# A change to a kernel

A Trainium2 kernel in raw Bass. Each change is traced through the code before it is run; then its result is given, and at the end why.

## The inputs

From the reference program:

~~~python
D_MODEL = 1024
BATCH = 1
SEQ = 512
DEPTH = 2
NORM_EPS = 1e-6
NEG_INF = -1e30
A_HEADS = 8
A_HEAD_DIM = 64
A_WIDTH = A_HEADS * A_HEAD_DIM
A_BRANCHES = ((128, 1), (512, 4), (2048, 16))
ATTN_BLOCK = 128
ROPE_THETA = 500000.0
ROPE_DIM = A_HEAD_DIM // 4
B_WIDTH = D_MODEL - A_WIDTH
CONV_WIDTH = 31
C_HEADS = 4
C_QK_DIM = 256
C_V_DIM = 512
C_QK_WIDTH = C_HEADS * C_QK_DIM
C_V_WIDTH = C_HEADS * C_V_DIM
RET_CHUNK = 128
RET_ROT_THETA = 10000.0
MOE_GROUPS = 4
MOE_EXPERTS_PER_GROUP = 8
MOE_EXPERTS = MOE_GROUPS * MOE_EXPERTS_PER_GROUP
MOE_TOP_K = 2
EXPERT_HIDDEN = 512
MOE_BLOCK = 128
EVEN_IN_WIDTH = 3 * A_WIDTH + 2 * B_WIDTH
ODD_IN_WIDTH = 2 * C_QK_WIDTH + 2 * C_V_WIDTH
N_EVEN = (DEPTH + 1) // 2
N_ODD = DEPTH // 2
kernel_name = 'hybrid_dilated_conv_retention_hmoe'
F32 = jnp.float32
_drawn_inputs = setup_inputs
def setup_inputs(seed: int = 0) -> dict:
    key = jax.random.key(seed)
    ks = jax.random.split(key, 20)
    def nrm(k, shape, scale):
        return jax.random.normal(k, shape, F32) * scale
    return {
        'x': nrm(ks[0], (BATCH, SEQ, D_MODEL), 1.0),
        'mix_norm': 1.0 + nrm(ks[1], (DEPTH, D_MODEL), 0.02),
        'ffn_norm': 1.0 + nrm(ks[2], (DEPTH, D_MODEL), 0.02),
        'final_norm': 1.0 + nrm(ks[3], (D_MODEL,), 0.02),
        'even_w_in': nrm(ks[4], (N_EVEN, D_MODEL, EVEN_IN_WIDTH), D_MODEL ** -0.5),
        'even_w_out': nrm(ks[5], (N_EVEN, A_WIDTH + B_WIDTH, D_MODEL), (A_WIDTH + B_WIDTH) ** -0.5),
        'conv_w': nrm(ks[6], (N_EVEN, CONV_WIDTH, B_WIDTH), CONV_WIDTH ** -0.5),
        'conv_b': nrm(ks[7], (N_EVEN, B_WIDTH), 0.02),
        'conv_norm_g': 1.0 + nrm(ks[8], (N_EVEN, B_WIDTH), 0.02),
        'conv_norm_b': nrm(ks[9], (N_EVEN, B_WIDTH), 0.02),
        'odd_w_in': nrm(ks[10], (N_ODD, D_MODEL, ODD_IN_WIDTH), D_MODEL ** -0.5),
        'odd_w_out': nrm(ks[11], (N_ODD, C_V_WIDTH, D_MODEL), C_V_WIDTH ** -0.5),
        'router_w1': nrm(ks[12], (DEPTH, D_MODEL, MOE_GROUPS), D_MODEL ** -0.5),
        'router_b1': nrm(ks[13], (DEPTH, MOE_GROUPS), 0.01),
        'router_w2': nrm(ks[14], (DEPTH, D_MODEL, MOE_EXPERTS), D_MODEL ** -0.5),
        'router_b2': nrm(ks[15], (DEPTH, MOE_EXPERTS), 0.01),
        'expert_w_gate': nrm(ks[16], (DEPTH, MOE_EXPERTS, D_MODEL, EXPERT_HIDDEN), D_MODEL ** -0.5),
        'expert_w_up': nrm(ks[17], (DEPTH, MOE_EXPERTS, D_MODEL, EXPERT_HIDDEN), D_MODEL ** -0.5),
        'expert_w_down': nrm(ks[18], (DEPTH, MOE_EXPERTS, EXPERT_HIDDEN, D_MODEL), EXPERT_HIDDEN ** -0.5),
    }
def setup_inputs(seed=0):
    import zlib
    import numpy as np
    out = dict(_drawn_inputs(seed))
    spreads = {}
    factors = {'final_norm': 9.008, 'router_b1': 4.78, 'router_b2': 2.847}
    for name, (base, spread) in spreads.items():
        noise = np.random.default_rng([zlib.crc32(name.encode()), seed]).standard_normal(out[name].shape)
        drawn = base * np.exp(spread * noise) if base else spread * noise
        out[name] = __import__('jax').numpy.asarray(drawn.astype(out[name].dtype))
    for name, factor in factors.items():
        out[name] = (out[name] * factor).astype(out[name].dtype)
    return out
~~~

## The kernel

This version passes the check below. Parts that the changes do not touch are left out, as marked.

~~~python
from contextlib import ExitStack
import numpy as np
import concourse.bass as bass
from concourse import mybir
F32 = mybir.dt.float32
F32R = mybir.dt.float32r
U32 = mybir.dt.uint32
BF16 = mybir.dt.bfloat16
ALU = mybir.AluOpType
ACT = mybir.ActivationFunctionType
AX = mybir.AxisListType
P = 128
SEQ, DM, DEPTH = 512, 1024, 2
TILES = SEQ // P
KC = DM // P
# ... lines 16 to 28 left out
GROUPS, PER_GROUP = 4, 8
EXPERTS = GROUPS * PER_GROUP
HID = 512
HC = HID // P
# ... lines 33 to 39 stand in the diff
AHEAD = 3
TURN_LAG, VALUE_LAG = 2, 3
TURN_HEAD = 6
ST_AT = [0, 4 * P, 7 * P, 9 * P]
SLOTS = 3
BLOCK = 4096
HALF = BLOCK // 2
FIRST = 64
SLOT_AT = [0] + list(range(FIRST, SEQ - P, P)) + [SEQ - P]
SLOT_TILES = len(SLOT_AT)
ARENA = 55168
EMPTY = 4096.0
# ... lines 52 to 57 stand in the diff
BLOCKS = ([("gate", 0), ("up", 0)] +
          [block for e in range(1, STEPS) for block in (("gate", e), ("down", e - 1), ("up", e))] + [("down", STEPS - 1)])
BLOCK_AT = {block: n for n, block in enumerate(BLOCKS)}
SUM_BANKS = (1, 7)
SUMS = [(e, e + 1) for e in range(0, BIG, 2)] + [(BIG,)] + [(e, e + 1) for e in range(BIG + 1, STEPS - 3, 2)]
SUM_IN_STEP = {steps[-1] + 2: n for n, steps in enumerate(SUMS)}
LAST = tuple(range(SUMS[-1][-1] + 1, STEPS))
IN_PSUM = (2, 3)
def shape_constants():
    p = np.arange(P)
    ident = np.eye(P, dtype=np.float32)
    ones = np.ones((P, P), np.float32)
    before = (p[:, None] < p[None, :]).astype(np.float32)
# ... lines 71 to 115 left out
    def plan(self, name, bank=None):
# ... lines 117 to 121 left out
    def at(self, *name):
        return self.jobs[name]
    def place_of(self, *name):
        return self.order.index(self.jobs[name][0])
def plan_banks():
    b = Banks()
    def norm(n, layer=None):
# ... lines 129 to 180 left out
    b.before_experts = [list(b.uses)]
# ... lines 182 to 224 left out
def trunk_kernel(nc, x, even_w_in, even_w_out, odd_w_in, odd_w_out, expert_w_gate, expert_w_up, expert_w_down,
                 gains, conv_w, conv_p, router_w, router_b, c_square, c_tab_a, c_tab_r, c_slot, c_small, out):
    banks = plan_banks()
# ... lines 228 to 240 left out
    with ExitStack() as ctx:
        def sem(name):
            return ctx.enter_context(nc.semaphore(name))
        psum = ctx.enter_context(nc.psum_tensor("psum", [P, 8, 512], F32))
        base = (nc.sbuf_base + 31) // 32 * 32
        ctx.enter_context(nc.sbuf_tensor("arena", [P, ARENA + 8], F32))
        top = [0]
        def place(name, shape, dt=F32, at=None):
            size = int(np.prod(shape[1:])) // (2 if dt == BF16 else 1)
            if at is None:
                at, top[0] = top[0], top[0] + (size + 7) // 8 * 8
            assert at + size <= ARENA, name
            return nc.alloc_sbuf_tensor_at(name, shape, dt, offset=base + 4 * at)[tuple([slice(None)] * len(shape))]
# ... lines 254 to 262 left out
        xs = place("xs", [P, TILES * DM])
# ... lines 264 to 267 left out
        slot_no = place("slot_no", [P, SEQ])
# ... lines 269 to 279 left out
        shared = top[0]
# ... lines 281 to 312 left out
        x_e = place("x_e", [P, 2, DM], at=shared)
# ... lines 314 to 322 left out
        rows = place("rows", [P, TOPK * TILES, EXPERTS], F32R)
        both = place("both", [P, TILES, EXPERTS], BF16)
        count_w = place("count_w", [P, 2, P], BF16)
        rt = place("rt", [P, 1072])
        junk = [place("junk_first", [P, DM], at=shared), place("junk", [P, DM], at=shared + 12800)]
        in_uT = place("in_uT", [P, BLOCK], at=uT_at)
        token_at = uT_at + BLOCK
# ... lines 330 to 336 stand in the diff
        in_pair = [place(f"in_pair{b}", [P, BLOCK], at=pair_at[b]) for b in range(2)]
        ring = [[raw[1], raw[2], free_a, raw[0], in_pair[1], free_b, in_pair[0], in_uT, xs],
                [raw[2], raw[0], free_a, raw[1], in_uT, free_b, in_pair[0], in_pair[1], xs]]
        over_w = [raw[0], in_pair[1], free_b]
        over_xT = raw[2][:, 0:KC * P].rearrange("p (j t) -> p j t", j=KC)
        over_hT = raw[2][:, KC * P:(KC + HC) * P].rearrange("p (j t) -> p j t", j=HC)
        over_x = raw[2][:, 2 * DM:3 * DM]
        over_y = raw[2][:, 3 * DM:4 * DM]
# ... lines 345 to 368 left out
        fine = [take(32).rearrange("p (q n) -> p q n", q=TILES) for _ in range(TOPK)]
        prod = take(TOPK * TILES * EXPERTS)
        prod_all = prod[:, 0:SLOT_TILES * EXPERTS]
        chosen_all = take(TOPK * TILES * EXPERTS).rearrange("p (k q n) -> p k q n", k=TOPK, q=TILES)
        chosen_k = [chosen_all[:, k] for k in range(TOPK)]
        table = take(SLOT_TILES * EXPERTS)
        in_slot = table[:, EXPERTS:3 * EXPERTS].rearrange("p (k n) -> p k n", k=2)
# ... lines 376 to 381 stand in the diff
        cos_a, sin_a, bias_a = tab_a[:, 0], tab_a[:, 1], tab_a[:, 2]
        bank_full = [sem(f"bank_full{b}") for b in range(8)]
        bank_free = [sem(f"bank_free{b}") for b in range(8)]
        landed = [sem(f"landed{s}") for s in range(SLOTS)]
        ring_landed = [[sem(f"ring_landed{s}_{half}") for half in range(2)] for s in range(RING)]
# ... lines 387 to 420 left out
        class MoePass:
            def __init__(self, tag, over_pass=False):
# ... lines 423 to 430 left out
                if over_pass:
# ... lines 432 to 440 left out
                    self.table = sem(f"{tag}_table")
                    self.go = sem(f"{tag}_go")
                self.gathered = [sem(f"{tag}_gathered{b}") for b in range(buffers)]
                self.xT_psum = sem(f"{tag}_xT_psum")
                self.xT_ok = sem(f"{tag}_xT_ok")
# ... lines 446 to 452 left out
        main = MoePass("m")
# ... lines 454 to 458 left out
        index_ok = sem("index_ok")
        lists_read = sem("lists_read")
        reduced = sem("reduced")
        chosen = sem("chosen")
        placed = sem("placed")
        set_ok = sem("set_ok")
# ... lines 465 to 470 stand in the diff
        o_in = odd_w_in[0].rearrange("(p j) n -> p j n", j=KC)
        o_out = odd_w_out[0].rearrange("(h j p) n -> p h j n", h=R_HEADS, p=P)
        wg_dram = expert_w_gate.rearrange("l e (p j) n -> l e p (j n)", j=KC)
        wu_dram = expert_w_up.rearrange("l e (p j) n -> l e p (j n)", j=KC)
        wd_dram = expert_w_down.rearrange("l e (j p) n -> l e p j n", j=HC)
# ... lines 476 to 481 left out
        def half_of(n, half, by_columns):
            if by_columns:
                return raw[n % SLOTS].rearrange("p (j c n) -> p c j n", j=HC, c=2)[:, half]
# ... lines 485 to 488 left out
            return w[:, :].rearrange("p (j n) -> p j n", j=j)
        def rows_in_step(e):
            return P if e == BIG else FIRST
# ... lines 492 to 498 stand in the diff
        def sums_before(layer, e):
            n = next((n for n, steps in enumerate(SUMS) if e in steps), len(SUMS))
            return TILES * (layer * len(SUMS) + n)
        def sum_no(layer, n, q):
            return TILES * (layer * len(SUMS) + n) + q
        def ring_at(layer, n):
            return 16 * (layer * len(range(n % RING, 3 * STEPS, RING)) + n // RING + 1)
# ... lines 506 to 510 left out
        def copied(eng, *name):
            b, u, _ = banks.at(*name)
            eng.wait_ge(bank_free[b], u + 1)
        def last_product(n):
# ... lines 515 to 521 left out
            bank, _, full = banks.at(*name)
# ... lines 523 to 528 left out
        def half_used(n, half):
# ... lines 530 to 533 left out
            bank, _, full = banks.at("out1", odd_blocks[n - first_odd][1], 0, 3)
            return bank_full[bank], full
        def split_hi(act, n, halves=(0, 1)):
# ... lines 537 to 541 left out
            for half in halves:
                if n == first_odd:
                    act.wait_ge(*((main.down_psum, STEPS - 3) if half == 0 else (main.up_psum, STEPS)))
                elif n:
                    act.wait_ge(*half_used(n - 1, half))
                nc.scalar.activation(part(w_hi[half]), half_of(n, half, by_columns), ACT.Copy).then_inc(hi_ok[half], 1)
# ... lines 548 to 554 left out
        def _(sp):
            m = main
            def freed(n):
                if n == first_odd:
                    sp.wait_ge(m.down_psum, STEPS - 2)
                elif n == first_odd + 1:
                    sp.wait_ge(m.up_psum, STEPS - 1)
                elif n == first_odd + 2:
                    sp.wait_ge(m.down_psum, STEPS - 1)
                elif n >= SLOTS:
                    sp.wait_ge(lo_ok[1], n - SLOTS + 1)
            def fill(n, parts):
                freed(n)
                for dst, src in parts:
                    sp.dma_start(dst, src).then_inc(landed[n % SLOTS], 16)
            def blocked(n):
                return raw[n % SLOTS].rearrange("p (j n) -> p j n", j=KC)
            for q in range(TILES):
                sp.dma_start(h[:, q], x_dram[:, q]).then_inc(rows_in[q], 16)
            for b in even_blocks:
# ... lines 575 to 579 left out
                elif n < 2:
                    value, gate_at = 3 * A_WIDTH + n * 256, 3 * A_WIDTH + B_WIDTH + n * 256
                    if not n:
                        for dst, src in ((slice(0, 256), gate_at), (slice(256, 512), value)):
                            sp.dma_start(blocked(n)[:, 0:4, dst], w_in[:, 0:4, src:src + 256]).then_inc(first_landed, 16)
# ... lines 585 to 588 left out
                    fill(n, [(blocked(n), w_in[:, :, c * 512:(c + 1) * 512])])
            def full_bank(*name):
                b, _, full = banks.at(*name)
                sp.wait_ge(bank_full[b], full)
# ... lines 593 to 599 stand in the diff
                    elif n in (2, 5):
                        sp.wait_ge(pv_done, TILES * A_HEADS)
                        sp.wait_ge(csum, 6)
                    elif n == 6:
                        sp.wait_ge(*half_used(first_odd - 1, 0))
                    else:
                        full_bank("out0", 1, TILES - 1)
                elif n in (0, 1, 3):
                    sp.wait_ge(lo_ok[1], n_dense - 2 + (0, 1, None, 2)[n])
# ... lines 609 to 617 left out
            def experts(layer):
                past = STEPS * layer
# ... lines 620 to 622 left out
                def expert(step):
                    if step < EARLY:
                        return step
                    if not spilled:
                        sp.wait_ge(index_ok, 2 * layer + 2)
# ... lines 628 to 634 left out
                for n, (kind, e) in enumerate(BLOCKS):
# ... lines 636 to 638 left out
                    else:
                        last_kind, last_e = BLOCKS[n - RING]
                        sp.wait_ge(used[last_kind], past + last_e + 1)
                    w = ring[layer][n % RING]
                    for half in range(2):
# ... lines 644 to 649 left out
                        sp.dma_start(dst, part_of).then_inc(ring_landed[n % RING][half], 16)
                if not layer:
                    odd_fill(odd_blocks[0])
                sp.wait_ge(spill_ok, layer + 1)
                most = sp.value_load(load[0:1, layer:layer + 1], min_val=0, max_val=SEQ)
                with sp.If(most > FIRST):
                    o = over[layer]
                    sp.wait_ge(o.zeroed, 1)
                    for k in range(TOPK):
                        for q in range(TILES):
                            sp.dma_start(y_rows[:, k, q], over_y).then_inc(o.cleared, 16)
                    for c in range(1, SLOT_TILES):
                        with sp.Fori(0, EXPERTS) as e:
                            sp.wait_ge(o.go, e + (EXPERTS * (c - 1) + 1))
                            for k, src in enumerate((wg_dram, wu_dram, wd_dram)):
                                dst = over_w[k] if k < 2 else chunks_of(over_w[k], HC)
                                sp.dma_start(dst, one(src, layer, e)).then_inc(over_landed[layer], 16)
                    sp.wait_ge(moe_done, layer + 1)
                    for q in range(TILES):
                        for k in range(TOPK):
                            sp.dma_start(y_back[k][q], y_rows[:, k, q]).then_inc(over_landed[layer], 16)
# ... lines 671 to 686 left out
            for q in range(TILES - 1):
                sp.wait_ge(xs_ready, 4 * TILES + q + 1)
                sp.dma_start(out_dram[:, q], xs[:, q * DM:(q + 1) * DM]).then_inc(out_sent, 16)
            for half in range(2):
                c = slice(half * 512, (half + 1) * 512)
                sp.wait_ge(xs_ready, 5 * TILES + half)
                sp.dma_start(out_dram[:, TILES - 1, c], xs[:, (TILES - 1) * DM:][:, c]).then_inc(out_sent, 16)
            sp.wait_ge(out_sent, 16 * (TILES + 1))
        @block.tensor
        def _(pe):
            def open_bank(*name):
                b, u, _ = banks.at(*name)
                if u:
                    pe.wait_ge(bank_free[b], u)
                return psum[:, b], bank_full[b]
# ... lines 702 to 713 left out
            def norm(n, layer=None):
# ... lines 715 to 730 left out
            def dense_half(n, half, names, x_hi, x_lo, channels_out, norm=None, tiles=None, ends=True, chunks=None):
                pe.wait_ge(lo_ok[half], n + 1)
                hi, lo = parts(half)
                for i in tiles or range(len(names)):
# ... lines 735 to 737 left out
                    else:
                        b, _, _ = banks.at(*name)
# ... lines 740 to 760 left out
            def warm(b, times):
                for _ in range(times):
                    nc.tensor.matmul(psum[:, b, 0:2 * P], ones, count_w.rearrange("p a t -> p (a t)"), start=True, stop=True)
            def transpose_tokens(m, src, r):
                for j in range(KC):
                    at = j * r
                    mm = nc.tensor.transpose(psum[:, at // 512, at % 512:at % 512 + r], src[0:r, j:DM:KC], ident[0:r, 0:r])
                mm.then_inc(m.xT_psum, 1)
# ... lines 769 to 812 left out
            def experts(layer):
                m, past = main, STEPS * layer
                dst, full = open_bank("pos", layer)
                pe.wait_ge(count_ok, layer + 1)
                warm(banks.at("pos", layer)[0], WARM[0])
                pe.wait_ge(chosen, layer + 1)
                for q in range(TILES):
                    for t in range(q + 1):
                        nc.tensor.matmul(dst[:, q * EXPERTS:(q + 1) * EXPERTS], before if t == q else ones, both[:, t],
                                         start=(t == 0), stop=(t == q))
                for t in range(TILES):
# ... lines 824 to 851 stand in the diff
                        pe.wait_ge(ring_landed[n % RING][half], ring_at(layer, n))
                    return chunks_of(ring[layer][n % RING], HC if kind == "down" else KC), ready
                def sum_tile(e, q):
                    if e not in SUM_IN_STEP:
# ... lines 856 to 859 left out
                    pe.wait_ge(m.y_lo_ok, past + SUMS[n][-1] + 1)
                    if at:
                        pe.wait_ge(m.added, at)
                    if e == BIG - 1:
                        pe.wait_ge(m.xT_ok, past + e + (q > 0) + 1)
                    for i, of in enumerate(SUMS[n]):
                        for y in (y_hi, y_lo):
                            for half in range(2):
                                r = slice(0, P) if of == BIG else slice(half * FIRST, (half + 1) * FIRST)
                                src = y[half] if of == BIG else y[of % 2][r]
                                mm = nc.tensor.matmul(psum[:, SUM_BANKS[half]], to_token[r, at % 2, i], src,
# ... lines 871 to 886 stand in the diff
                        transpose_tokens(m, x_e[:, (e + 1) % 2], rows_in_step(e + 1))
                    sum_tile(e, 1)
# ... lines 889 to 899 stand in the diff
            def down(layer, e, w, ready):
                m, past = main, STEPS * layer
                pe.wait_ge(m.hidT_ok, past + e + 1)
                if e >= 2:
                    pe.wait_ge(m.y_lo_ok, past + e - 1 + (e in (BIG, BIG + 1)))
# ... lines 905 to 908 left out
            def over_pass(layer):
                m = over[layer]
                pe.wait_ge(m.lists, 1)
                pe.wait_ge(main.y_lo_ok, STEPS * (layer + 1))
                pe.wait_ge(main.added, sum_no(layer, len(SUMS) - 1, TILES - 1) + 1)
# ... lines 914 to 918 left out
                mm.then_inc(m.table, 1)
                for c in range(1, SLOT_TILES):
                    with pe.Fori(0, EXPERTS) as e:
# ... lines 922 to 924 left out
                        pe.wait_ge(m.gathered[0], 16 * n)
                        transpose_tokens(m, over_x, P)
                        pe.wait_ge(m.xT_ok, n)
# ... lines 928 to 937 left out
            def last_sums(layer, last_down, spilled):
                m, past = main, STEPS * layer
                slot = [e % 2 for e in LAST[:-1]] + [2]
                def some(q, i):
                    for n, y in enumerate((y_hi[slot[i]], y_lo[slot[i]])):
                        for half in range(2):
                            b, _, _ = banks.at("last", layer, q, half)
# ... lines 945 to 949 left out
                def early(q):
                    if q == 0:
                        pe.wait_ge(m.last_token_ok, layer + 1)
                        pe.wait_ge(m.added, sum_no(layer, len(SUMS) - 1, TILES - 1) + 1)
                        pe.wait_ge(m.y_lo_ok, past + STEPS - 1)
                    for i in range(len(LAST) - 1):
                        some(q, i)
                def tokens(q):
                    for half in range(2):
                        b, _, _ = banks.at("last", layer, q, half)
# ... lines 960 to 975 left out
                pe.wait_ge(m.y_lo_ok, past + STEPS)
# ... lines 977 to 1038 left out
            for n in range(len(units) + VALUE_LAG):
# ... lines 1040 to 1054 left out
                if m >= 0:
                    q, hd = units[m]
                    if hd == 0:
                        o_dst, _ = open_bank("O", q)
# ... lines 1059 to 1174 left out
        def _(act):
            def bank(*name):
                b, _, full = banks.at(*name)
                act.wait_ge(bank_full[b], full)
                return psum[:, b], bank_free[b]
            def copy_rows(n, q, halves=(0, 1)):
                t = slice(q * P, (q + 1) * P)
                for half in (halves if n % 2 == 0 else (1,)):
                    src, free = bank("norm", n, q, half)
                    src = src.rearrange("p (c t) -> p c t", c=4)
                    if n % 2 == 0:
                        nc.scalar.activation(uT_hi[:, 4 * half:4 * half + 4, t], src, ACT.Copy).then_inc(norm_hi, 1)
                    else:
                        nc.scalar.activation(uT[:, 4 * half:4 * half + 4, t], src, ACT.Copy).then_inc(free, 1)
            def norm(n, tiles=range(TILES)):
                for q in tiles:
# ... lines 1191 to 1206 left out
                    nc.scalar.activation(stat[:, 8 + q:9 + q], stat[:, q:q + 1], ACT.Sqrt, bias=stat[:, 40:41],
                                         scale=1.0 / DM).then_inc(root, 1)
# ... lines 1209 to 1237 left out
            for c in range(4):
                src, free = bank("proj", "q", c)
                nc.scalar.activation(rawT[:, c], src, ACT.Copy).then_inc(free, 1)
            split_hi(act, 4)
            for c in range(4):
# ... lines 1243 to 1245 left out
                nc.scalar.activation(rawT[:, c], src, ACT.Copy).then_inc(free, 1)
# ... lines 1247 to 1257 left out
            for q in range(TILES):
                src, free = bank("v", q)
                nc.scalar.activation(v0[:, q], src, ACT.Copy).then_inc(free, 1)
            split_hi(act, 5, (1,))
            def turned(q):
                src, _ = bank("aT", q)
                nc.scalar.activation(cat_hi[:, 0:4, q * P:(q + 1) * P], src.rearrange("p (c t) -> p c t", c=4),
                                     ACT.Copy).then_inc(aT_hi, 1)
            def swish(c):
# ... lines 1267 to 1270 left out
                nc.scalar.activation(cat_hi[:, 4 + c], conv[:, 4 + c], ACT.Copy).then_inc(b_hi, 1)
            for n in range(2, len(units) + VALUE_LAG):
                m = n - TURN_LAG
                if 0 <= m < len(units):
# ... lines 1275 to 1279 left out
                    nc.scalar.activation(probT[:, m % 2, 0:w], src[:, 0:w], ACT.Copy).then_inc(free, 1)
# ... lines 1281 to 1299 left out
            def store_rows(layer):
                act.wait_ge(xs_ready, TILES * (2 * layer + 2))
                act.dma_start(xs_rows, xs[:, :].rearrange("p (q d) -> p q d", q=TILES)).then_inc(xs_stored, 16)
            def silu(m, n, wide):
                w = HID if wide else HID // 2
                act.wait_ge(m.gate_psum, n)
                nc.scalar.activation(silu_g[:, 0:w], psum[:, 2, 0:w], ACT.Silu).then_inc(m.silu_ok, 1)
# ... lines 1307 to 1311 left out
            def copy_y(m, n, free, dst, src):
                act.wait_ge(m.down_psum, n)
                act.wait_ge(m.y_free, free)
                nc.scalar.activation(dst, src, ACT.Copy).then_inc(m.y_act, 1)
            def keep_y(layer, e):
                act.wait_ge(main.down_psum, STEPS * layer + e + 1)
                if sums_before(layer, e):
                    act.wait_ge(main.summed, sums_before(layer, e))
# ... lines 1320 to 1325 left out
                ins.then_inc(main.y_hi_ok, 1)
            def moe(layer):
                m, past = main, STEPS * layer
                nc.scalar.activation(count_w, square[:, 1:3], ACT.Copy).then_inc(count_ok, 1)
                for q in range(TILES):
                    src, free = bank("logitsT", layer, q)
                    nc.scalar.activation(silu_g[0:NROUT, q * P:(q + 1) * P], src[0:NROUT, 0:P], ACT.Copy).then_inc(free, 1)
                act.wait_ge(reduced, 2 * layer + 1)
# ... lines 1334 to 1341 stand in the diff
                    if e:
                        if e >= 3:
                            act.wait_ge(m.down_psum, n - 3)
                        copy_hidden(m, n - 1, hidT[:, (e - 1) % 2], e - 1 == BIG)
# ... lines 1346 to 1378 left out
            def turned_y(hd):
                for q in range(TILES):
                    src, _ = bank("yT", hd, q)
                    nc.scalar.activation(yT_parts[hd][0][:, :, q * P:(q + 1) * P], src.rearrange("p (c t) -> p c t", c=4),
                                         ACT.Copy).then_inc(yT_hi_ok, 1)
            def hi(kind, hd, halves=(0, 1)):
                split_hi(act, block_no[("odd", kind, hd)], halves)
            def values(hd):
                for q in range(TILES):
                    src, free = bank("rv", hd, q)
                    nc.scalar.activation(v1[:, q], src, ACT.Copy).then_inc(free, 1)
# ... lines 1390 to 1424 left out
        def _(dve):
            V = nc.vector
            steps = [0]
            def link(ins):
                steps[0] += 1
                ins.then_inc(step, 1)
                dve.wait_ge(step, steps[0])
            def bank(*name):
                b, _, full = banks.at(*name)
                dve.wait_ge(bank_full[b], full)
                return psum[:, b], bank_free[b]
            def norm(n, q):
# ... lines 1437 to 1492 left out
            def rotate(which):
                for c in range(4):
# ... lines 1495 to 1502 left out
                    V.tensor_tensor(t, t, sm[:, n % 2], ALU.add).then_inc(rot_done, 1)
# ... lines 1504 to 1538 left out
            def summed(a, b, c, d, which):
                if which:
                    copied(dve, "cmean")
                V.tensor_tensor(crt, a, b, ALU.add).then_inc(csum, 1)
                V.tensor_tensor(crs, c, d, ALU.add).then_inc(csum, 1)
                dve.wait_ge(csum, 3 * which + 2)
                V.tensor_tensor(crt, crt, crs, ALU.add).then_inc(csum, 1)
# ... lines 1546 to 1549 left out
            for n in range(len(units) + VALUE_LAG + 2):
# ... lines 1551 to 1564 left out
                if 0 <= m < len(units) and m % A_HEADS == A_HEADS - 1:
                    q = units[m][0]
                    b, _, _ = banks.at("O", q)
                    dve.wait_ge(pv_done, m + 1)
                    V.tensor_tensor(a_out[:, q].rearrange("p (h d) -> p h d", h=A_HEADS),
                                    psum[:, b].rearrange("p (h d) -> p h d", h=A_HEADS),
                                    stat[:, 32:40].unsqueeze(2).broadcast_to([P, A_HEADS, A_DIM]), ALU.mult) \
                        .then_inc(bank_free[b], 1)
# ... lines 1573 to 1602 left out
            for half in range(2):
                if half:
                    split_lo(dve, 6, 1)
                for q in range(TILES):
                    src, free = bank("out0", half, q)
                    dst = h[:, q, half * 512:(half + 1) * 512]
                    V.tensor_tensor(dst, dst, src, ALU.add).then_inc(free, 1)
# ... lines 1610 to 1623 left out
            def route(layer):
                src, free = bank("logits", layer)
                V.tensor_tensor(logit, src[:, 0:TILES * NROUT].rearrange("p (q n) -> p q n", q=TILES),
                                br[:, layer].unsqueeze(1).broadcast_to([P, TILES, NROUT]), ALU.add).then_inc(free, 1)
# ... lines 1628 to 1630 left out
                V.tensor_tensor(diff1.rearrange("p (q g) -> p q g", q=TILES), group,
                                best.unsqueeze(2).broadcast_to([P, TILES, GROUPS]), ALU.subtract).then_inc(reduced, 1)
# ... lines 1633 to 1642 left out
                for k in range(TOPK):
                    ins = V.tensor_tensor(chosen_k[k].rearrange("p q (g e) -> p q g e", g=GROUPS),
                                          of_group.unsqueeze(3).broadcast_to(by_group),
                                          fine[k].unsqueeze(2).broadcast_to(by_group), ALU.mult)
                link(ins)
                V.tensor_tensor(both, chosen_k[0], chosen_k[1], ALU.add).then_inc(chosen, 1)
                for k in range(TOPK):
# ... lines 1650 to 1657 stand in the diff
                V.tensor_tensor(oh_first, slot_no[:, 0:P].unsqueeze(1).broadcast_to([P, TOPK * TILES, P]),
# ... lines 1659 to 1664 stand in the diff
                make_lists(0, 1, link, index_ok)
                dve.wait_ge(exp_done, 2 * layer + 2)
                link(V.tensor_reduce(gp, exps1.rearrange("p (q g) -> p q g", q=TILES), AX.X, ALU.add))
                link(V.tensor_scalar(pick, exps2, 1.0, None, ALU.add))
# ... lines 1669 to 1672 left out
                V.tensor_tensor(prod.rearrange("p (c n) -> p c n", n=EXPERTS), chosen_all.rearrange("p k q n -> p (k q) n"),
                                gates.unsqueeze(2).broadcast_to([P, TOPK * TILES, EXPERTS]), ALU.mult).then_inc(placed, 1)
                dve.wait_ge(index_ok, 2 * layer + 1)
                link(V.scalar_tensor_tensor(out=gate_late, in0=rank, scalar=float(FIRST), in1=gates, op0=ALU.is_ge,
                                            op1=ALU.mult))
# ... lines 1678 to 1683 stand in the diff
                t, p = table[:, 0:EXPERTS], prod_all[:, 0:EXPERTS]
                link(V.scalar_tensor_tensor(out=spill_tmp, in0=counted, scalar=64.0, in1=number, op0=ALU.mult, op1=ALU.subtract))
                link(V.tensor_reduce(most_f, spill_tmp[:, ANY], AX.X, ALU.max))
                link(V.tensor_scalar(in_spill[:, ANY], spill_tmp[:, ANY], most_f, None, ALU.is_equal))
                link(V.scalar_tensor_tensor(out=counted[:, ANY], in0=in_spill[:, ANY], scalar=-float(FIRST), in1=counted[:, ANY],
                                            op0=ALU.mult, op1=ALU.add))
# ... lines 1690 to 1709 left out
                V.tensor_tensor(index[:, 0, ANY, 0], t[:, ANY], p[:, ANY], ALU.add).then_inc(index_ok, 1)
                dve.wait_ge(index_ok, 2 * layer + 2)
                place_gates()
            def place_gates():
# ... lines 1714 to 1728 left out
                V.tensor_copy(in_slot[FIRST:, :, BIG + 1:], in_slot[0:FIRST, :, BIG + 1:]).then_inc(gates_ok, 1)
            def spill_gates(layer):
                dve.wait_ge(index_ok, 2 * layer + 2)
# ... lines 1732 to 1739 left out
            def make_lists(first, last, link, done):
# ... lines 1741 to 1746 left out
                V.tensor_tensor(both_at[:, :, 0], t, p, ALU.add).then_inc(done, 1)
            def copy_tokens(m, n, dst, r):
                dve.wait_ge(m.xT_psum, n)
                if r == P:
                    ins = V.tensor_copy(dst[:, :, 0:r].rearrange("p (b c) t -> p b c t", b=2),
                                        psum[:, 0:2].rearrange("p b (c t) -> p b c t", t=P))
# ... lines 1753 to 1758 stand in the diff
                dve.wait_ge(m.silu_ok, n)
                V.tensor_tensor(hid[:, 0:w], silu_g[:, 0:w], psum[:, 3, 0:w], ALU.mult).then_inc(m.hid_ok, 1)
            def copy_y(m, n, free, dst, src):
                dve.wait_ge(m.down_psum, n)
                dve.wait_ge(m.y_free, free)
                V.tensor_copy(dst, src).then_inc(m.y_dve, 1)
            def keep_y(layer, e):
                dve.wait_ge(main.y_hi_ok, STEPS * layer + e + 1)
# ... lines 1767 to 1770 left out
                ins.then_inc(main.y_lo_ok, 1)
            def tokens_of(layer, n, q):
                at = sum_no(layer, n, q)
                if at > 1:
                    dve.wait_ge(main.summed, at - 1)
                steps_of = SUMS[n]
                wide = [P, len(steps_of), P]
                V.tensor_tensor(to_token[:, at % 2, 0:len(steps_of)],
                                slot_no[:, q * P:(q + 1) * P].unsqueeze(1).broadcast_to(wide),
                                slot_token[:, steps_of[0]:steps_of[-1] + 1].unsqueeze(2).broadcast_to(wide),
                                ALU.is_equal).then_inc(main.token_ok, 1)
            def add_sum(layer, n, q):
                dve.wait_ge(main.summed, sum_no(layer, n, q) + 1)
                for half in range(2):
                    dst = h[:, q, half * 512:(half + 1) * 512]
                    ins = V.tensor_tensor(dst, dst, psum[:, SUM_BANKS[half]], ALU.add)
                ins.then_inc(main.added, 1)
            def moe(layer):
# ... lines 1789 to 1802 stand in the diff
                        tokens_of(layer, n, 3)
                        add_sum(layer, n, 2)
                    elif e:
                        keep_y(layer, e - 1)
                    if e == 1:
                        spill_gates(layer)
                    if e == STEPS - 1:
                        for i, of in enumerate(LAST):
                            ins = V.tensor_scalar(last_token[:, i], slot_no, slot_token[:, of:of + 1], None, ALU.is_equal)
                        ins.then_inc(m.last_token_ok, 1)
# ... lines 1813 to 1818 stand in the diff
                    if e + 1 in SUM_IN_STEP:
                        tokens_of(layer, SUM_IN_STEP[e + 1], 0)
                        tokens_of(layer, SUM_IN_STEP[e + 1], 1)
                most = dve.value_load(load[0:1, layer:layer + 1], min_val=0, max_val=SEQ)
                keep_y(layer, STEPS - 1)
                with dve.If(most > FIRST):
# ... lines 1825 to 1829 left out
                    dve.wait_ge(m.table, 1)
                    steps_here = [1]
                    def link_here(ins):
                        steps_here[0] += 1
                        ins.then_inc(m.table, 1)
                        dve.wait_ge(m.table, steps_here[0])
# ... lines 1836 to 1850 left out
                def add_last(q):
                    for half in range(2):
                        src, free = bank("last", layer, q, half)
                        dst = h[:, q, half * 512:(half + 1) * 512]
                        V.tensor_tensor(dst, dst, src, ALU.add).then_inc(free, 1)
# ... lines 1856 to 1888 left out
            def residual(hd, half):
                for q in range(TILES):
                    src, free = bank("out1", hd, half, q)
                    dst = h[:, q, half * 512:(half + 1) * 512]
                    V.tensor_tensor(dst, dst, src, ALU.add).then_inc(free, 1)
# ... lines 1894 to 1897 left out
            def rotate_heads(hd):
                for a in (0, 2):
# ... lines 1900 to 1912 left out
                    V.tensor_tensor(qkT[:, a + 1], qkT[:, a + 1], gn, ALU.add).then_inc(radd, 1)
# ... lines 1914 to 1918 left out
            def group_norm(hd):
# ... lines 1920 to 1922 left out
                for q in range(TILES):
                    src, _ = bank("inner", hd, q)
# ... lines 1925 to 1984 left out
        def _(pool):
# ... lines 1986 to 1997 left out
            def gather(m, e, b):
                G.indirect_dma_start(x_e[0:rows_in_step(e), b], None, xs_dram, bass.IndirectOffsetOnAxis(ap=rows_of(e), axis=0),
                                     bounds_check=SEQ - 1, oob_is_err=False).then_inc(m.gathered[b], 16)
            def over_gather(m, c, e, n):
# ... lines 2002 to 2004 left out
                G.indirect_dma_start(over_x, None, xs_dram, bass.IndirectOffsetOnAxis(ap=gather_at[:, 0:1], axis=0),
                                     bounds_check=SEQ - 1, oob_is_err=False).then_inc(m.gathered[0], 16)
            def over_scatter(m, c, e, n):
# ... lines 2008 to 2010 left out
                G.indirect_dma_start(y_dram, bass.IndirectOffsetOnAxis(ap=scatter_at[:, 0:1], axis=0), over_y, None,
                                     bounds_check=TOPK * SEQ - 1, oob_is_err=False).then_inc(m.scattered, 16)
                pool.wait_ge(m.scattered, 16 * n)
                pool.sem_inc(m.y_free, 1)
            for layer in range(DEPTH):
# ... lines 2016 to 2028 stand in the diff
                    m = over[layer]
                    pool.wait_ge(m.lists, 2)
                    pool.wait_ge(m.cleared, 16 * TOPK * TILES)
# ... lines 2032 to 2064 left out
~~~

## The check

Each version is built for the chip and then run in the instruction-level simulator with its race detector on. The run must end, and the outputs must be finite and agree with the reference within bounds. A version can fail by a data race, a semaphore race, a deadlock, NaN or inf, wrong values, a read of memory that it has not written, or a refusal by the build. The simulator fills memory that was never written with NaN and refuses most reads of bytes that still belong to an earlier tile. The race detector takes semaphore waits and drains, with what follows from them, as order. Queue order serves between TensorE's matmuls and transposes, except in the row-tile case below; on another engine it does not order a compute instruction's write after an earlier compute instruction's read, whatever the distance. It also counts as data races, when nothing orders them, two engines on one PSUM bank and 32-partition quadrant, reads included; two matmuls from different row tiles of one tiling mode into one bank and quadrant; and two Pool instructions in which different Q7 cores both read or both write the same 16 partitions, the cores being counted from each operand's start partition. A wait on an engine's compute instruction covers its earlier compute instructions. Most reads of SBUF or PSUM bytes last written under another tensor's name are refused, padding included.

## Change 1, to the kernel above

~~~diff
--- before.py
+++ after.py
@@ -33,7 +33,7 @@
 TOPK = 2
 NROUT = GROUPS + EXPERTS
 N_CONST = 7
-WARM = (46, 17, 27, 12, 14)
+WARM = (46, 8)
 START = (12, 4, 1, 1, 12)
 CONV_AT = 22
 TAP_UNITS = 21
@@ -52,6 +52,7 @@
 LAST_BANKS = (0, 1, 4, 7, 5, 6, 2, 3)
 STEPS = EXPERTS
 EARLY = 4
+DIRECT = 2
 BIG = 16
 ANY = slice(EARLY, EXPERTS)
 RING = 9
@@ -330,7 +331,9 @@
         xeT = place("xeT", [P, 2, KC, P], at=token_at)
         hidT = place("hidT", [P, 2, HC, P], at=token_at + 2 * KC * P)
         to_token = place("to_token", [P, 2, 2, P], F32R, at=token_at + 2 * (KC + HC) * P)
-        oh_first = place("oh_first", [P, TOPK * TILES, P], F32R, at=token_at)
+        oh_first = place("oh_first", [P, TOPK * TILES, P], F32R, at=shared + 2 * DM)
+        oh_direct = place("oh_direct", [P, DIRECT, TILES, FIRST], at=token_at + 2 * (KC + HC) * P)
+        x_direct = place("x_direct", [P, DIRECT, 512], at=shared + 3 * DM)
         y_hi.append(place("y_hi2", [P, 512], F32R, at=token_at))
         y_lo.append(place("y_lo2", [P, 512], F32R, at=token_at + 512))
         y_back = [[a[:, q * DM:(q + 1) * DM] for q in range(TILES)] for a in (xs, free_a)]
@@ -376,6 +379,7 @@
         slot_token, slot_gate = in_slot[:, 0], in_slot[:, 1]
         gate_at_first, gate_tmp = table[:, 3 * EXPERTS:4 * EXPERTS], table[:, 4 * EXPERTS:5 * EXPERTS]
         rank = take(TOPK * TILES)
+        place_direct = gate_tmp[:, 0:DIRECT * TILES].rearrange("p (e q) -> p e q", e=DIRECT)
         most_f = take(1)
         ident, ones, before = square[:, 0], count_w[:, 0], count_w[:, 1]
         mean_w, swap = square[:, 3], square[:, 4]
@@ -465,6 +469,10 @@
         count_ok = sem("count_ok")
         moe_done = sem("moe_done")
         gates_ok = sem("gates_ok")
+        direct_ok = sem("direct_ok")
+        direct_psum = sem("direct_psum")
+        direct_act = sem("direct_act")
+        direct_dve = sem("direct_dve")
         spill_ok = sem("spill_ok")
         w_in = even_w_in[0].rearrange("(p j) n -> p j n", j=KC)
         w_out = even_w_out[0].rearrange("(j p) n -> p j n", p=P)
@@ -492,7 +500,7 @@
         def turns_of(e):
             return range(2) if e == BIG else range(1)
         def times(layer, e):
-            return layer * (STEPS // 2) + e // 2 + 1
+            return layer * ((STEPS - DIRECT) // 2) + (e - DIRECT) // 2 + 1
         def last_tile(q):
             b, _, _ = banks.at("last", 1, q, 0)
             return psum[:, b:b + 2].rearrange("p b n -> p (b n)")
@@ -593,7 +601,7 @@
             def ring_free(layer, n):
                 if n == RING - 1:
                     sp.wait_ge(xs_stored, 16 * (layer + 1))
-                    full_bank("norm", 2 * layer + 1, TILES - 1, 1)
+                    sp.wait_ge(direct_psum, DIRECT * (layer + 1))
                 elif not layer:
                     if n in (0, 1, 3):
                         sp.wait_ge(lo_ok[1], first_odd - 2 + (0, 1, None, 2)[n])
@@ -824,28 +832,26 @@
                     mm = nc.tensor.matmul(dst[:, TILES * EXPERTS:(TILES + 1) * EXPERTS], ones, both[:, t],
                                           start=(t == 0), stop=(t == TILES - 1))
                 mm.then_inc(full, 1)
+                warm(banks.at("table", layer)[0], WARM[1])
+                pe.wait_ge(bank_free[0], banks.before_experts[layer][0])
+                pe.wait_ge(direct_ok, DIRECT * layer + 1)
+                direct_rows(layer, 0)
                 dst, full = open_bank("table", layer)
-                warm(banks.at("table", layer)[0], WARM[1])
                 pe.wait_ge(placed, 2 * layer + 1)
                 for k in range(TOPK * TILES):
                     mm = nc.tensor.matmul(dst[:, 0:EXPERTS], oh_first[:, k], rows[:, k], start=(k == 0),
                                           stop=(k == TOPK * TILES - 1))
                 mm.then_inc(full, 1)
-                b, _, _ = banks.at("pos", layer)
-                copied(pe, "pos", layer)
-                warm(b, WARM[2])
-                dst, full = open_bank("slot_gate", layer)
-                pe.wait_ge(placed, 2 * layer + 2)
-                for k in range(TOPK * TILES):
-                    mm = nc.tensor.matmul(dst[:, 0:EXPERTS], oh_first[:, k].bitcast(F32), prod[:, k * EXPERTS:(k + 1) * EXPERTS],
-                                          start=(k == 0), stop=(k == TOPK * TILES - 1))
-                mm.then_inc(full, 1)
-                warm(b, WARM[3])
-                for b in range(8):
-                    pe.wait_ge(bank_free[b], banks.before_experts[layer][b])
-                pe.wait_ge(m.gathered[0], 16 * times(layer, 0))
-                transpose_tokens(m, x_e[:, 0], FIRST)
-                warm(2, WARM[4])
+                pe.wait_ge(bank_free[1], banks.before_experts[layer][1])
+                turn_direct(layer, 0)
+                def slot_gates():
+                    dst, full = open_bank("slot_gate", layer)
+                    pe.wait_ge(placed, 2 * layer + 2)
+                    for k in range(TOPK * TILES):
+                        mm = nc.tensor.matmul(dst[:, 0:EXPERTS], oh_first[:, k].bitcast(F32),
+                                              prod[:, k * EXPERTS:(k + 1) * EXPERTS],
+                                              start=(k == 0), stop=(k == TOPK * TILES - 1))
+                    mm.then_inc(full, 1)
                 def weights(kind, e):
                     n = BLOCK_AT[kind, e]
                     def ready(half):
@@ -871,16 +877,25 @@
                                                       start=(i == 0 and y is y_hi), stop=(of == SUMS[n][-1] and y is y_lo))
                     mm.then_inc(m.summed, 1)
                 for e in range(STEPS):
+                    if e == 1:
+                        for b in range(8):
+                            pe.wait_ge(bank_free[b], banks.before_experts[layer][b])
                     if e:
                         pe.wait_ge(m.silu_ok, past + e)
+                    else:
+                        copied(pe, "table", layer)
                     product = full_width if e == BIG else half_width
                     pe.wait_ge(m.xT_ok, past + e + 1)
                     w, ready = weights("gate", e)
                     product(xeT[:, e % 2], w, 2, ready, m.gate_psum)
+                    if not e:
+                        pe.wait_ge(direct_ok, DIRECT * (layer + 1))
+                        direct_rows(layer, 1)
+                        slot_gates()
                     if e:
                         turned(layer, e - 1)
                     sum_tile(e, 0)
-                    if e < STEPS - 1:
+                    if DIRECT <= e + 1 < STEPS:
                         pe.wait_ge(m.gathered[(e + 1) % 2], 16 * times(layer, e + 1))
                         if e + 1 == BIG:
                             pe.wait_ge(m.added, sum_no(layer, SUM_IN_STEP[e], 0) + 1)
@@ -889,11 +904,28 @@
                     if e:
                         down(layer, e - 1, *weights("down", e - 1))
                     sum_tile(e, 2)
+                    if not e:
+                        copied(pe, "slot_gate", layer)
                     w, ready = weights("up", e)
                     product(xeT[:, e % 2], w, 3, ready, m.up_psum)
+                    if not e:
+                        turn_direct(layer, 1)
                     sum_tile(e, 3)
                 pe.wait_ge(spill_ok, layer + 1)
                 return pe.value_load(load[0:1, layer:layer + 1], min_val=0, max_val=SEQ), weights("down", STEPS - 1)
+            def direct_rows(layer, e):
+                for q in range(TILES):
+                    tile = xs[:, q * DM:(q + 1) * DM].rearrange("p (i c j) -> p c i j", c=2, j=4)
+                    for c in range(2):
+                        mm = nc.tensor.matmul(psum[c * FIRST:(c + 1) * FIRST, 0], oh_direct[:, e, q], tile[:, c],
+                                              start=(q == 0), stop=(q == TILES - 1))
+                mm.then_inc(direct_psum, 1)
+            def turn_direct(layer, e):
+                pe.wait_ge(direct_act, DIRECT * layer + e + 1)
+                pe.wait_ge(direct_dve, DIRECT * layer + e + 1)
+                for j in range(4):
+                    mm = nc.tensor.transpose(psum[:, 1, j * P:(j + 1) * P], x_direct[:, e, j:512:4], ident)
+                mm.then_inc(main.xT_psum, 1)
             def turned(layer, e):
                 pe.wait_ge(main.hid_ok, STEPS * layer + e + 1)
                 transpose_hidden(main, e == BIG)
@@ -1334,8 +1366,16 @@
                 nc.scalar.activation(exps1, diff1, ACT.Exp).then_inc(exp_done, 1)
                 act.wait_ge(reduced, 2 * layer + 2)
                 nc.scalar.activation(exps2, diff2, ACT.Exp).then_inc(exp_done, 1)
+                def direct_rows(e):
+                    act.wait_ge(direct_psum, DIRECT * layer + e + 1)
+                    nc.scalar.activation(x_direct[:, e, 0:256], psum[:, 0, 0:256], ACT.Copy).then_inc(direct_act, 1)
+                direct_rows(0)
                 for e in range(STEPS):
                     n = past + e + 1
+                    if e == 0:
+                        silu(m, n, False)
+                        direct_rows(1)
+                        continue
                     if e:
                         act.wait_ge(m.hid_ok, n - 1)
                     silu(m, n, e == BIG)
@@ -1650,8 +1690,16 @@
                     ins = V.tensor_tensor(rows[:, k * TILES:(k + 1) * TILES], chosen_k[k],
                                           small[:, 12 + k * TILES:12 + (k + 1) * TILES].unsqueeze(2)
                                           .broadcast_to([P, TILES, EXPERTS]), ALU.mult)
+                dve.wait_ge(chosen, layer + 1)
+                link(V.tensor_scalar(place_direct, both[:, :, 0:DIRECT].rearrange("p q e -> p e q"), -EMPTY, EMPTY,
+                                     ALU.mult, ALU.add))
                 src, free = bank("pos", layer)
                 pos = src[:, 0:TILES * EXPERTS].rearrange("p (q n) -> p q n", q=TILES)
+                link(V.tensor_tensor(place_direct, place_direct, pos[:, :, 0:DIRECT].rearrange("p q e -> p e q"), ALU.add))
+                for e in range(DIRECT):
+                    V.tensor_tensor(oh_direct[:, e], slot_no[:, 0:FIRST].unsqueeze(1).broadcast_to([P, TILES, FIRST]),
+                                    place_direct[:, e].unsqueeze(2).broadcast_to([P, TILES, FIRST]), ALU.is_equal) \
+                        .then_inc(direct_ok, 1)
                 link(V.tensor_tensor(prod.rearrange("p (k q n) -> p k q n", k=TOPK, q=TILES), chosen_all,
                                      pos.unsqueeze(1).broadcast_to([P, TOPK, TILES, EXPERTS]), ALU.mult))
                 link(V.tensor_reduce(rank, prod.rearrange("p (c n) -> p c n", n=EXPERTS), AX.X, ALU.add))
@@ -1659,6 +1707,8 @@
                                 rank.unsqueeze(2).broadcast_to([P, TOPK * TILES, P]), ALU.is_equal).then_inc(placed, 1)
                 V.tensor_copy(counted, src[:, TILES * EXPERTS:(TILES + 1) * EXPERTS]).then_inc(free, 1)
                 copied(dve, "pos", layer)
+                direct_rows(layer, 0)
+                turned_direct(layer, 0)
                 src, free = bank("table", layer)
                 V.tensor_copy(table[:, 0:EXPERTS], src[:, 0:EXPERTS]).then_inc(free, 1)
                 copied(dve, "table", layer)
@@ -1678,6 +1728,7 @@
                 src, free = bank("slot_gate", layer)
                 V.tensor_copy(gate_at_first, src[:, 0:EXPERTS]).then_inc(free, 1)
                 copied(dve, "slot_gate", layer)
+                direct_rows(layer, 1)
                 spill(layer)
             def spill(layer):
                 number = slot_no[:, 0:EXPERTS]
@@ -1753,6 +1804,13 @@
                 else:
                     ins = V.tensor_copy(dst[:, :, 0:r], psum[:, 0].rearrange("p (c t) -> p c t", t=r))
                 ins.then_inc(m.xT_ok, 1)
+            def direct_rows(layer, e):
+                dve.wait_ge(direct_psum, DIRECT * layer + e + 1)
+                V.tensor_copy(x_direct[:, e, 256:], psum[:, 0, 256:]).then_inc(direct_dve, 1)
+            def turned_direct(layer, e):
+                dve.wait_ge(main.xT_psum, STEPS * layer + e + 1)
+                V.tensor_copy(xeT[:, e % 2, :, 0:FIRST].rearrange("p (c j) t -> p j c t", c=2),
+                              psum[:, 1].rearrange("p (j c t) -> p j c t", j=4, c=2)).then_inc(main.xT_ok, 1)
             def hidden(m, n, wide):
                 w = HID if wide else HID // 2
                 dve.wait_ge(m.up_psum, n)
@@ -1789,14 +1847,13 @@
                 m, past = main, STEPS * layer
                 copy_rows(2 * layer + 1, TILES - 1)
                 route(layer)
-                copy_tokens(m, past + 1, xeT[:, 0], FIRST)
                 dve.wait_ge(gates_ok, layer + 1)
                 for e in range(STEPS):
                     n = SUM_IN_STEP.get(e)
                     if n is not None:
                         add_sum(layer, n, 0)
                         tokens_of(layer, n, 2)
-                    if e < STEPS - 1:
+                    if DIRECT <= e + 1 < STEPS:
                         copy_tokens(m, past + e + 2, xeT[:, (e + 1) % 2], rows_in_step(e + 1))
                     if n is not None:
                         add_sum(layer, n, 1)
@@ -1813,6 +1870,8 @@
                     if e:
                         dve.wait_ge(m.hidT_psum, past + e)
                     hidden(m, past + e + 1, e == BIG)
+                    if not e:
+                        turned_direct(layer, 1)
                     if n is not None:
                         add_sum(layer, n, 3)
                         keep_y(layer, e - 1)
@@ -2016,13 +2075,12 @@
                 m, past = main, STEPS * layer
                 pool.wait_ge(index_ok, 2 * layer + 1)
                 pool.wait_ge(xs_stored, 16 * (layer + 1))
-                gather(m, 0, 0)
-                gather(m, 1, 1)
-                for e in range(STEPS - 2):
-                    pool.wait_ge(m.xT_psum, past + e + 1)
-                    if e + 2 == EARLY:
-                        pool.wait_ge(index_ok, 2 * layer + 2)
-                    gather(m, e + 2, e % 2)
+                gather(m, DIRECT, 0)
+                gather(m, DIRECT + 1, 1)
+                pool.wait_ge(index_ok, 2 * layer + 2)
+                for e in range(EARLY, STEPS):
+                    pool.wait_ge(m.xT_psum, past + e - 1)
+                    gather(m, e, e % 2)
                 pool.wait_ge(spill_ok, layer + 1)
                 most = pool.value_load(load[0:1, layer:layer + 1], min_val=0, max_val=SEQ)
                 with pool.If(most > FIRST):
~~~

### Trace

1. The hunks, in order.
- `WARM` shrinks to two entries, and `DIRECT = 2` is new.
- `oh_first` moves to `shared + 2 * DM`. `oh_direct` takes the bytes of `to_token`, and `x_direct` sits at `shared + 3 * DM`. `place_direct` is a view of `gate_tmp`.
- Four semaphores are new: `direct_ok`, `direct_psum`, `direct_act`, `direct_dve`.
- `times` now counts gathers from step 2.
- SP: the ninth ring slot (`xs`) waits on `direct_psum` instead of the norm bank.
- PE: `direct_rows` writes bank 0 and `turn_direct` writes bank 1. `slot_gates` moves into step 0, and the bank waits into step 1.
- ACT: it copies columns 0:256 of bank 0, for experts 0 and 1.
- DVE: it builds `oh_direct`, copies columns 256: of bank 0, and fills `xeT` from bank 1.
- Pool: gathers begin at step 2.

2. Sizes.
`x_e` is 2 × 1024 words, shared+0 to 2048. `oh_first` is 8 × 128 = 1024 words, 2048 to 3072. `x_direct` is 2 × 512 = 1024 words, 3072 to 4096. These three do not overlap. `oh_direct` is 2 × 4 × 64 = 512 words, exactly `to_token`'s 2 × 2 × 128. What else lies over `shared` is in lines left out.

3. Does `oh_direct` hold the right rows?
For a chosen token `place_direct` is 4096 - 4096 + pos = pos, and for another it is 4096 + pos, which never equals a slot in 0 to 63. `dve.wait_ge(chosen, layer + 1)` covers `both`, and the two `link` calls cover `place_direct`. `bank("pos", layer)` is called before pos is read. Values are right.

4. Are the products and transposes laid out consistently?
`"p (i c j) -> p c i j"` with j=4, c=2 gives i=128, so feature d = 8i + 4c + j. Row c*64+slot, column 4i+j of bank 0 holds it. The moving width is 128 × 4 = 512, which is one bank. The two outputs take partitions 0:64 and 64:128, so quadrants 0,1 and 2,3. The Trainium skill's PSUM page says that the bits a group's first matmul clears are per bank and quadrant, so the interleaved groups c=0 and c=1 do not clear each other. K is 128 in both, so no different row tiles arise. `x_direct[:, e, j:512:4]` gives 128 columns i, transposed to column j*128 + c*64 + slot. `turned_direct` stores chunk 4c+j, as `src[0:r, j:DM:KC]` does. This closes.

5. Bytes of `oh_direct` against `to_token`.
The first `SUM_IN_STEP` key is 1 + 2 = 3, so `tokens_of` first writes in DVE step e=2. By then DVE has passed `dve.wait_ge(direct_psum, DIRECT * layer + 2)`, so the products for expert 1 have read `oh_direct`. In layer 1 `oh_direct` is rewritten after DVE waited on `summed` for every layer 0 sum. It closes.

6. Does PE step 0 lock up?
- PE waits `direct_ok` 1, issued by DVE after pos, then issues `direct_rows(0)`.
- It waits `placed` 1, which DVE increments before its own wait for `direct_psum`.
- `turn_direct(0)` waits `direct_act` 1 and `direct_dve` 1. Both copies depend only on `direct_psum` 1 and earlier work.
- DVE then meets `xT_psum` 1, raises `xT_ok` to 1 and copies the table.
- PE runs gate(0). It waits `direct_ok` 2, already given, and then runs `slot_gates`, which waits `placed` 2; DVE gives that before it reads slot_gate.
- ACT runs `silu` for n=1 and then `direct_rows(1)`. DVE reaches `direct_rows(1)` after slot_gate.
- PE does up(0), then `turn_direct(1)` with both counters at 2.
- DVE's `hidden` for step 0 precedes `turned_direct(1)`, and needs only `silu_ok` and `up_psum`.

No cycle is printed. `xT_ok` gains 2 + 30 = 32 per layer, so `STEPS` matches.

7. Gather counts.
`times(0,2)` = 0 + 0 + 1 = 1 and `times(0,31)` = 29//2 + 1 = 15. In layer 1 `times(1,3)` = 15 + 1 = 16. Each buffer has 15 gathers per layer, which agrees. Pool for e=4 waits `xT_psum` past+3, meaning that step 2's transposes have read buffer 0. For e=31 it waits past+30, which covers step 29. It closes.

8. Is `xs` refilled too early?
Ring slot 8 waits `direct_psum` 2 per layer, and the second increment follows the last read of `xs` by PE. `xs_stored` covers the ACT-issued store. It closes.

9. Is bank 0 read safely?
PE increments `direct_psum` once, on the last matmul. ACT runs:
`act.wait_ge(direct_psum, DIRECT * layer + e + 1)` and then `nc.scalar.activation(x_direct[:, e, 0:256], psum[:, 0, 0:256], ACT.Copy)`.
DVE runs:
`dve.wait_ge(direct_psum, DIRECT * layer + e + 1)` and then `V.tensor_copy(x_direct[:, e, 256:], psum[:, 0, 256:])`.
Both wait for value 1 in layer 0 and take all 128 partitions of bank 0. The columns are disjoint, the bank is one.
Does anything order one copy after the other? `direct_act` is awaited only by PE in `turn_direct`, and so is `direct_dve`. Before its copy DVE waits on its own pos copy. Before its copy ACT waits on `reduced` 2. Neither waits on the other's completion. PE's joint wait comes after both copies.

10. Does the same hold for expert 1?
ACT's copy follows `silu` for n=1, which needs gate_psum. DVE's copy follows `copied(dve, "slot_gate", layer)`. PE sends `direct_rows(1)` after the gate product, so slot_gate being full implies neither ACT's copy nor its order. ACT's copy and DVE's are again unordered, in both layers.

11. Is a read beside a read harmless?
The Trainium skill's PSUM page says that a ScalarE read with a VectorE read on one bank and quadrant raises the collision even at disjoint columns, and the check counts reads among its PSUM conflicts. The existing code keeps such engines apart: `silu` reads bank 2 while `hidden` adds a read of bank 3, and DVE's `keep_y` waits `y_hi_ok` first. The suspicion stands.

12. Weighing.
Indices, layout, counts and waits elsewhere close as far as printed. Operands are legal: PSUM is touched by PE, ACT and DVE only. The overlay at `shared` and the bank plan stay partly unseen. The fault of steps 9 to 11 needs no special schedule, since the missing order is structural, and it is met in layer 0 at the first `direct_rows`. The forecast is a data race: ACT and DVE reading PSUM bank 0 together.

Verdict before the run: it fails with a data race (chance of passing: 4 in 100).

### Result

The version failed with a data race.

~~~text
PsumBankConflict: PSUM bank conflict (core 0): Activation READ(psum) and the earlier DVE READ(psum) both use PSUM bank 0, partitions 0-31, and nothing orders them: the earlier instruction is DVE instruction #327 and engine Activation is only synchronized with DVE instructions through #321.
Prior Instruction I-18995 : DVE TensorCopy wait:S[direct_psum]>=1 out=[dt.float32@x_direct_114_set+256:[[1024, 128], [1, 256]]] in=[dt.float32@psum_set+256:[[4096, 128], [1, 256]]]  update:S[direct_dve]++1
Current Instruction I-17309 : ACT Activation wait:S[direct_psum]>=1 out=[dt.float32@x_direct_114_set:[[1024, 128], [1, 256]]] in=[dt.float32@psum_set:[[4096, 128], [1, 256]], 0, 1, 0] func=ActivationFunctionType.Copy  update:S[direct_act]++1
~~~

## Trying a fix

Steps 9 to 11 found it. DVE instruction #327, reading `psum_set+256`, is the direct_dve copy; Activation, at `psum_set`, is synchronized only through #321. Both wait only for direct_psum. One wait on direct_act in DVE's shared helper serves both experts and adds no wait on ACT.

~~~diff
--- before.py
+++ after.py
@@ -1807,4 +1807,5 @@
             def direct_rows(layer, e):
                 dve.wait_ge(direct_psum, DIRECT * layer + e + 1)
+                dve.wait_ge(direct_act, DIRECT * layer + e + 1)
                 V.tensor_copy(x_direct[:, e, 256:], psum[:, 0, 256:]).then_inc(direct_dve, 1)
             def turned_direct(layer, e):
~~~

Each DVE copy now follows ACT's copy, and PE already waits for both before it rewrites bank 0. For expert 1, ACT first needs gate_psum, whose product needs only the first xT_ok, raised earlier, so no cycle appears. Each later direct_act increment follows DVE's previous copy through PE. The remaining risk is a hidden second fault: the overlays at shared, the unseen bank plan, or the warm call placed before the table bank is opened. Chance of passing: 77 in 100.

The patched version passed the check.

The run confirms that the added wait orders both pairs of reads in the simulator; the patched version was not run on a chip. It cures the fault. It gives up the overlap of the two copies, and DVE's `spill` now also follows ACT's first `silu`. The forecast's "needs only the first xT_ok" is false: PE also waits there for `copied(pe, "table", layer)` and `ring_landed`.

## Why change 1 failed

The deciding rule comes from the check and the Trainium skill's PSUM page: two engines on one bank and 32-partition quadrant need an order, reads included. Before the change Pool gathered these rows into `x_e`, and only their transposes stood in PSUM; DVE alone copied those out, in `copy_tokens` after `xT_psum`, so no ACT read met its read. A chip would be exposed to harm: the page measures overlapping ScalarE and VectorE reads ending in error 1004 with mostly wrong data.

The trace in hindsight. Step 9 decided it, and step 11 supplied the rule that reads conflict.

Step 2 is wrong in saying that whatever else lies over `shared` is left out: `junk_first` is printed at `shared`, within the first 1024 words of `x_e`, and `junk` at `shared + 12800`. The recount agrees: `times(0,31)` is 15, `times(1,3)` is 16, and `xT_ok` gains 32 per layer.

The result confirms step 9 for expert 0. Step 10's pair for expert 1 is the same fault by the code; the message does not name it, and the patched version orders it too. The patched version keeps the layout, counts and overlays of steps 2 to 8, so on the paths that the run took its pass settles them in the simulator, along with the overlay and the bank plan that step 12 left partly unseen.

To carry over. When a change splits the evacuation of one PSUM bank and 32-partition quadrant between ScalarE and VectorE, check that waits order one engine's read after the other's; disjoint columns and a shared producer semaphore do not order them.
